# A change to a kernel

A Trainium2 kernel in raw Bass. Each change is traced through the code before it is run; then its result is given, and at the end why.

## The inputs

From the reference program:

~~~python
D_MODEL = 1024
BATCH = 1
SEQ = 512
DEPTH = 2
N_MIXERS = 2
N_CONV_LAYERS = (DEPTH + 1) // 2
N_ATTN_LAYERS = DEPTH // 2
CONV_WIDTH = 3
N_HEADS = 16
HEAD_DIM = D_MODEL // N_HEADS
GRID_W = 64
WIN_H_MAX = 8
WIN_W = 16
D_FF = 4 * D_MODEL
NORM_EPS = 1e-6
kernel_name = "hybrid_shortconv_natten2d_encoder"
_drawn_inputs = setup_inputs
def setup_inputs(seed: int = 0) -> dict:
    key = jax.random.key(seed)
    ks = jax.random.split(key, 16)
    d = D_MODEL
    f32 = jnp.float32
    nrm = lambda k, shp, s: jax.random.normal(k, shp, f32) * s
    return {
        "x": nrm(ks[0], (BATCH, SEQ, d), 1.0),
        "norm_mix": 1.0 + nrm(ks[1], (DEPTH, d), 0.05),
        "conv_w_in": nrm(ks[2], (N_CONV_LAYERS, d, 3 * d), d ** -0.5),
        "conv_w": nrm(ks[3], (N_CONV_LAYERS, CONV_WIDTH, d), CONV_WIDTH ** -0.5),
        "conv_w_out": nrm(ks[4], (N_CONV_LAYERS, d, d), d ** -0.5),
        "attn_w_qkv": nrm(ks[5], (N_ATTN_LAYERS, d, 3 * d), d ** -0.5),
        "attn_rpb": nrm(ks[6], (N_ATTN_LAYERS, N_HEADS, 2 * WIN_H_MAX - 1, 2 * WIN_W - 1), 0.5),
        "attn_w_o": nrm(ks[7], (N_ATTN_LAYERS, d, d), d ** -0.5),
        "norm_mlp": 1.0 + nrm(ks[8], (DEPTH, d), 0.05),
        "mlp_w_up": nrm(ks[9], (DEPTH, d, D_FF), d ** -0.5),
        "mlp_w_down": nrm(ks[10], (DEPTH, D_FF, d), D_FF ** -0.5),
        "norm_final": 1.0 + nrm(ks[11], (d,), 0.05),
    }
def setup_inputs(seed=0):
    import zlib
    import numpy as np
    out = dict(_drawn_inputs(seed))
    spreads = {}
    factors = {}
    for name, (base, spread) in spreads.items():
        noise = np.random.default_rng([zlib.crc32(name.encode()), seed]).standard_normal(out[name].shape)
        drawn = base * np.exp(spread * noise) if base else spread * noise
        out[name] = __import__('jax').numpy.asarray(drawn.astype(out[name].dtype))
    for name, factor in factors.items():
        out[name] = (out[name] * factor).astype(out[name].dtype)
    return out
~~~

## The kernel

This version passes the check below. Parts that the changes do not touch are left out, as marked.

~~~python
import concourse.bass as bass
from concourse import mybir
from contextlib import ExitStack
P = 128
D = 1024
SEQ = 512
KT = D // P
HEADS = 16
HD = D // HEADS
ROWS, GW, WIN = 8, 64, 16
CHUNKS = 4
EPS = 1e-6
MLP_UNITS = 22 + 28 * (CHUNKS - 1)
W_CV = 0
W_B = 16
# ... lines 16 to 22 stand in the diff
SLOTS = 4
X_SLOTS = 4
NORMAL = ("P1", "P2", "P6", "P5", "P7", "P3", "P4")
# ... lines 26 to 33 stand in the diff
STARTS = (0, 1, CHUNKS + 1)
BY_UNIT = (0, 1, CHUNKS + 1)
FIRST_BANK = {"P1": 0, "P6": 0, "P7": 0, "P4": 0, "P5": 2, "P3": 2, "P2": 4}
UP_BANK = {"P1": 6, "P6": 6, "P7": 6, "P4": 6, "P5": 2, "P3": 2, "P2": 0}
X_SLOT_OF = {"P1": 0, "P2": 1, "P6": 2, "P5": 3}
# ... lines 39 to 50 left out
MATRIX = [(W_OUT, LAST, False)]
# ... lines 52 to 58 left out
Y_ROLES = ("Y11", "Y12", "Y21", "Y22")
# ... lines 60 to 66 left out
        elif s in (1, SEQ_ATTN):
# ... lines 68 to 81 left out
KEYS = [(0, 24), (8, 31), (24, 31), (40, 24)]
HALVES = [(0, 1), (3, 2)]
# ... lines 84 to 89 left out
def up_unit(n, m):
    return mlp_first(n, 0) + m
# ... lines 92 to 98 stand in the diff
        return W_OUT + 8 + w - W_V
# ... lines 100 to 105 stand in the diff
def by_block(tc):
    return [t for t in range(N_SECOND) if t not in BY_UNIT].index(tc)
# ... lines 108 to 113 left out
def adds_after(tc, name):
    order = order_of(tc)
# ... lines 116 to 118 left out
def first_bank(tc, name):
    return 2 if name == "P4" and tc in ENDS else FIRST_BANK[name]
def x_index(tc, pos):
# ... lines 122 to 128 stand in the diff
    with ctx:
        def sb(name, shape, dt=f32):
            return ctx.enter_context(nc.sbuf_tensor(name, shape, dt))
        def sem(name):
            return ctx.enter_context(nc.semaphore(name))
        xs = sb("xs", [P, 4, D])
        a_h = sb("a_h", [P, KT, SEQ], f32r)
        a_l = sb("a_l", [P, KT, SEQ], f32r)
# ... lines 137 to 139 left out
        wh_all = sb("w_h", [P, SLOTS, D], f32r)
        wl_all = sb("w_l", [P, SLOTS, D], f32r)
        hx = sb("hx", [P, 8 * D], f32r)
        big = sb("big", [P, 18 * D])
# ... lines 144 to 157 left out
        def second_form(t, w):
            return t[:, w % SLOTS, :].rearrange("p (k n) -> p k n", k=2)
        hraw = big[:, 0:4096].rearrange("p (k t) -> p k t", k=KT)
        S1 = big[:, 4096:5120].rearrange("p (k t) -> p k t", k=4)
        S2 = big[:, 5120:6144].rearrange("p (k t) -> p k t", k=4)
# ... lines 163 to 165 left out
        def block4(ap):
            return ap.rearrange("p (k t) -> p k t", k=4)
# ... lines 168 to 188 left out
        v_tile = [big[:, 6144 + D * t:6144 + D * (t + 1)] for t in range(4)]
# ... lines 190 to 197 left out
        h_h = hx[:, 0:4096].rearrange("p (k t) -> p k t", k=KT)
        h_l = hx[:, 4096:8192].rearrange("p (k t) -> p k t", k=KT)
        h_raw = big[:, 8192:10240].rearrange("p (k t) -> p k t", k=4)
# ... lines 201 to 206 stand in the diff
        def wo_part(name, low):
            if name in ("P5", "P6", "P3"):
                return s_part({"P5": "S1", "P6": "S2", "P3": "S4"}[name], low)
            k, t = {"P1": (0, 256), "P7": (0, 0), "P4": (4, 0), "P2": (4, 256)}[name]
# ... lines 211 to 218 left out
        banks = ctx.enter_context(nc.psum_tensor("bank", [P, 4096], f32))
        bank = [banks[:, 512 * b:512 * b + 512] for b in range(8)]
        def up_pair(name):
            return block4(banks[:, 512 * UP_BANK[name]:512 * UP_BANK[name] + 1024])
        score, tposed, attn_out = [bank[2:4], [bank[1], bank[7]]], bank[4:6], bank[6]
        attn_last = bank[7]
        sums, spread = bank[7][:, 0:4], bank[6]
        def norm_banks(n, half):
# ... lines 227 to 237 stand in the diff
            first, width = (0 if n == 0 else ROWS * KEYS[HALVES[half][0]][1]), ROWS * KEYS[HALVES[half][n]][1]
            return slice(first, first + width)
        def prob_at(half, par_, n):
            at = score_at(half, n)
            offset = par_ * PROB_W // 2
# ... lines 243 to 249 stand in the diff
        xs_in = sem("xs_in")
        par_in = sem("par_in")
        gb_in = sem("gb_in")
        y_first = {role: sem(f"{role}_first") for role in Y_ROLES}
        y_in = {role: sem(f"{role}_in") for role in Y_ROLES}
# ... lines 255 to 272 left out
        w_split = sem("w_split")
        unit_done = sem("unit_done")
        tile_done = sem("tile_done")
        taken = sem("taken")
        chain = sem("chain")
# ... lines 278 to 285 left out
        a_hi = sem("a_hi")
        a_ready = sem("a_ready")
# ... lines 288 to 309 left out
        out_ready = sem("out_ready")
        out_act = sem("out_act")
# ... lines 312 to 319 stand in the diff
        neg_ready = sem("neg_ready")
        exp_done = sem("exp_done")
# ... lines 322 to 332 left out
        s3_hi = sem("s3_hi")
        s3_lo = sem("s3_lo")
# ... lines 335 to 345 stand in the diff
        def tap(n, m):
            return par[:, (5 + n) * KT + m:(5 + n) * KT + m + 1]
        def loaded(q, role):
            return (y_in[role], 16 * q) if q else (y_first[role], 16)
        def source(w):
# ... lines 351 to 356 left out
            role, there, count = {"P1": ("Y11", *loaded(q, "Y11")), "P2": ("Y21", *loaded(q, "Y21")),
# ... lines 358 to 361 left out
        def a_place(n, half):
            return KT + 2 * KT * (n - 1) + KT * half
# ... lines 364 to 367 left out
        def block_count(tc, name):
            order = order_of(tc)
# ... lines 370 to 375 left out
        def _(sp):
            sp.dma_start(par[:], small).then_inc(par_in, 16)
            for k in range(KT):
# ... lines 379 to 396 stand in the diff
                        for t in range(4):
                            sp.dma_start(xs[:, t, :], x_tok[t]).then_inc(xs_in, 16)
            def load_matrix(q, roles=LOAD_ORDER):
                before = {at: role for role, at in ROOMS[q - 1].items()}
                for role in roles:
                    was = before[ROOMS[q][role]]
                    if q == SEQ_ATTN:
                        sp.wait_ge(pv_done, 2 * KT)
                        sp.wait_ge(s_lo["S4"], 2)
                    elif was != "free":
                        sp.wait_ge(w_split, part_end(q - 1, LAST_USE[was]))
# ... lines 408 to 439 left out
        def _(pool):
# ... lines 441 to 466 left out
            for role in LOAD_ORDER:
                pool.dma_start(room[ROOMS[0][role]], blocks[0, Y_ROLES.index(role)]).then_inc(y_first[role], 16)
            pool.dma_start(gb[:], gains).then_inc(gb_in, 16)
            pool.wait_ge(rows_in, 16 * ROWS)
            pool.wait_ge(masked_out, 16 * KT)
            for c in range(WIN):
                for blk in (0, 1, 3):
                    col = WIN * blk + c
                    start = min(max(col - WIN // 2, 0), GW - WIN)
                    at, first = start - KEYS[blk][0], start - col + WIN - 1
# ... lines 477 to 504 stand in the diff
                        pool.dma_start(v_shift[s - 1][HD:P, f], v_tile[s][0:HD, f]).then_inc(v_in, 16)
                    pool.dma_start(v_shift[s][0:HD, f], v_tile[s][HD:P, f]).then_inc(v_in, 16)
# ... lines 507 to 526 left out
        def _(pe):
            def three(dst, sh, sl, mh, ml, start, stop, again=False):
                nc.tensor.matmul(dst, sh, mh, start=start, stop=False, skip_group_check=again)
                nc.tensor.matmul(dst, sh, ml, start=False, stop=False, skip_group_check=again)
                return nc.tensor.matmul(dst, sl, mh, start=False, stop=stop, skip_group_check=again)
            def unit(w, b, half=None, ready=None, ks=range(KT)):
                wh, wl = first_form(wh_all, w), first_form(wl_all, w)
                cols = slice(0, SEQ) if half is None else slice(256 * half, 256 * half + 256)
                pe.wait_ge(w_split, w + 1)
                for k in ks:
                    if ready is not None:
                        pe.wait_ge(a_ready, ready + max(k + 1, 2))
                    last = three(bank[b][:, cols], wh[:, k, :], wl[:, k, :], a_h[:, k, cols], a_l[:, k, cols],
                                 k == 0, k == KT - 1, half is not None)
                if half != 0 and KT - 1 in ks:
                    last.then_inc(unit_done, 1)
# ... lines 543 to 551 left out
            def second(tc):
                order = order_of(tc)
                for pos, name in enumerate(order):
# ... lines 555 to 578 left out
                    xh, xl = x_part(tc, pos, False), x_part(tc, pos, True)
                    def step(k, t):
                        wh, wl = second_form(wh_all, w + k // 2), second_form(wl_all, w + k // 2)
# ... lines 582 to 607 left out
            def up_seven(n, c):
                q = 7 * n + 2 * c
                tb = 3 * n + c - 1
                first, order, _ = MATRIX[q]
                for pos, name in enumerate(order):
# ... lines 613 to 631 left out
                    dst = up_pair(name)
                    for u in range(2):
                        w = first + 2 * pos + u
                        wh, wl = second_form(wh_all, w), second_form(wl_all, w)
# ... lines 636 to 643 left out
            def mlp(n):
# ... lines 645 to 651 left out
                for m in range(4, KT):
                    pe.wait_ge(relu_done, 8 * n + m - 1)
                    unit(up_unit(n, m), up_bank(n, m))
                second(1 + CHUNKS * n)
# ... lines 656 to 676 stand in the diff
                    keys = slice(ROWS * c0, ROWS * (c0 + nk))
                    for q, k in ((q_h, k_h), (q_h, k_l), (q_l, k_h)):
# ... lines 679 to 683 left out
            def prob_transposes(half, j):
                if j == 0:
                    pe.wait_ge(banks_zero, 2)
# ... lines 687 to 697 left out
            def values(half, j):
# ... lines 699 to 707 left out
                for n, b in enumerate(HALVES[half]):
                    for c in range(2):
                        for par_ in range(2):
# ... lines 711 to 713 left out
                            dst = attn_last if j == KT - 1 and half else attn_out
# ... lines 715 to 717 left out
            def o_step(name, k, t):
                w = wo_unit(name) + k // 2
                wh, wl = second_form(wh_all, w), second_form(wl_all, w)
                xh, xl = wo_part(name, False), wo_part(name, True)
# ... lines 722 to 765 left out
            for w in range(5, W_OUT):
                if w < 20:
                    pe.wait_ge(taken, w - 3)
                else:
                    pe.wait_ge(h_ready, w - 19)
# ... lines 771 to 791 stand in the diff
                unit(W_QK + 2 * j + 2, q_bank(j + 1), ks=range(0 if j else 2, KT))
                prob_transposes(0, j)
                pe.wait_ge(s_free, 2 * j + 2)
                unit(W_QK + 2 * j + 3, k_bank(j + 1))
# ... lines 796 to 840 left out
        def _(act):
            def hi(w):
                if w >= W_END:
                    return
                src, there, count = source(w)
                act.wait_ge(there, count)
                act.wait_ge(unit_done, w - 3)
                nc.scalar.activation(wh_all[:, w % SLOTS, :], src, ACT.Copy).then_inc(w_hi, 1)
# ... lines 849 to 885 left out
            def a_round(n, half):
                at = slice(256 * half, 256 * half + 256)
                for k in range(KT):
                    act.wait_ge(tr_done, 8 * (n - 1) + 4 * half + k // 2 + 1)
                    src = bank[norm_banks(n, half)[k // 2]][:, 256 * (k % 2):256 * (k % 2) + 256]
                    nc.scalar.activation(a_h[:, k, at], src, ACT.Copy, scale=gain(n, k)).then_inc(a_hi, 1)
            def x_block(tc, name):
                pos = pos_of(tc, name)
                if name in ("P5", "P6", "P7", "P3"):
                    act.wait_ge(sb_ready, 4 * by_block(tc) + {"P5": 1, "P7": 2, "P6": 3, "P3": 4}[name])
                else:
                    act.wait_ge(xb_ready, 4 * by_block(tc) + {"P4": 1, "P1": 2, "P2": 4}[name])
                if name != "P4" and pos >= 3:
                    act.wait_ge(unit_done, product_end(tc, pos - 3))
# ... lines 900 to 906 stand in the diff
                act.wait_ge(c_relu, 4 * tb + i + 1)
                nc.scalar.activation(dst, dst, ACT.Square).then_inc(xb_ready, 1)
            def up_seven(n, c):
                tb, tc = 3 * n + c - 1, 1 + CHUNKS * n + c
                first = MATRIX[7 * n + 2 * c][0]
                for pos in range(7):
# ... lines 913 to 916 left out
                    act.wait_ge(unit_done, first + 2 * pos + 2)
# ... lines 918 to 925 left out
                    elif pos == 3:
                        nc.scalar.activation(X_BLOCK["X11"], up_pair("P5"), ACT.Copy).then_inc(up_copy, 1)
# ... lines 928 to 933 left out
                    elif pos == 5:
                        act.wait_ge(c_sum, 3 * tb + 3)
                        relu_square(tb, 2, X_BLOCK["X21"], X_BLOCK["X21"])
                    else:
# ... lines 938 to 945 stand in the diff
                for pos in range(7 if n is None else 5):
                    for u in range(2):
                        hi(first + 2 * pos + u + 4)
# ... lines 949 to 955 stand in the diff
                        if pos < 2:
                            x_rest(tc, pos + 4)
                        if pos == pos_of(tc, "P6"):
# ... lines 959 to 964 left out
                act.wait_ge(adds, adds_after(tc, "P3"))
# ... lines 966 to 982 left out
                for t in range(2):
                    act.wait_ge(adds, adds_after(tc, "P7") + t + 1)
                    squares(n, 2 + t, 0)
                    if n == 4:
                        last_root(t)
                        if t == 0:
                            act.wait_ge(xg_ready, 4)
                            nc.scalar.activation(xn[0], xg[0], ACT.Copy, scale=nrm[:, 5, 0:1]).then_inc(out_act, 1)
# ... lines 991 to 995 left out
                    return
# ... lines 997 to 1002 stand in the diff
                for m in range(KT):
                    w = up_unit(n, m)
                    act.wait_ge(unit_done, w + 1)
                    nc.scalar.activation(hraw[:, m, :], bank[up_bank(n, m)][:], ACT.Relu).then_inc(relu_done, 1)
                    hi(w + 4)
                    act.wait_ge(relu_done, 8 * n + m + 1)
                    nc.scalar.activation(hraw[:, m, :], hraw[:, m, :], ACT.Square).then_inc(h_ready, 1)
# ... lines 1010 to 1015 stand in the diff
                for c in range(1, CHUNKS):
                    up_seven(n, c)
                    second(tc + c)
            act.dma_start(raw_all[:, 0:4 * P], wave[0]).then_inc(first_in[0], 16)
# ... lines 1020 to 1022 left out
            nc.scalar.activation(wave_h[:, :, 0, :], stage(0), ACT.Copy).then_inc(piece_hi, 1)
            act.wait_ge(par_in, 16)
            for k in range(KT):
                act.wait_ge(x_in[k], 16)
                nc.scalar.activation(a_h[:, k, :], xT[:, k, :], ACT.Copy, scale=gain(0, k)).then_inc(a_hi, 1)
# ... lines 1028 to 1033 left out
            nc.scalar.activation(wh_all[:, 0, 0:512], raw_all[:, 0:512], ACT.Copy).then_inc(half_hi, 1)
            act.wait_ge(var_ready, 1)
            nc.scalar.activation(tok[:, 1, :], tok[:, 0, :], ACT.Sqrt).then_inc(std_ready, 1)
            act.wait_ge(unit_done, 1)
            nc.scalar.activation(wh_all[:, 0, 512:1024], raw_all[:, 512:1024], ACT.Copy).then_inc(w_hi, 1)
            for w in range(5, W_B + 4):
                hi(w)
            for m in range(KT):
                hi(W_B + m + 4)
# ... lines 1043 to 1073 stand in the diff
                    for par_ in range(2):
                        for n in range(2):
# ... lines 1076 to 1080 left out
                def evacuate(half):
                    act.wait_ge(t_done, 2 * j + (half + 1))
                    nc.scalar.activation(probT[half][:, 0:512], tposed[0][:], ACT.Copy).then_inc(pt_ready, 1)
# ... lines 1084 to 1151 left out
        def _(dve):
            steps = [0]
            def link(instruction):
                steps[0] = steps[0] + 1
                instruction.then_inc(chain, 1)
                dve.wait_ge(chain, steps[0])
            def lo(w):
                if w >= W_END:
                    return
                s = w % SLOTS
                src, _, _ = source(w)
                dve.wait_ge(w_hi, w + 1)
                nc.vector.tensor_tensor(wl_all[:, s, :], src, wh_all[:, s, :].bitcast(f32), ALU.subtract).then_inc(w_split, 1)
# ... lines 1165 to 1168 left out
            def x_first(tc, m):
                count = m + 1 if m < 5 else 3 * m - 9
                rest(tc, m // 4, slice(m % 4, m % 4 + 1), hraw[:, m:m + 1, 0:256], count)
            def x_sums(tc, k):
                count = 7 + 3 * k if k < 3 else 15
# ... lines 1174 to 1198 left out
                    nc.vector.tensor_tensor(room[at["Y12"]], room[at["Y12"]], room[at["Y11"]], ALU.subtract).then_inc(t_sum, 1)
# ... lines 1200 to 1204 left out
                    nc.vector.tensor_tensor(room[at["T2"]], room[at["Y12"]], room[at["Y22"]], ALU.subtract).then_inc(t_sum, 1)
# ... lines 1206 to 1215 left out
                    link(nc.vector.tensor_tensor(t0, t0, u_part("P1", False).bitcast(f32), ALU.subtract))
                elif i == 2:
                    nc.vector.tensor_tensor(t0, t0, u_part("P1", True).bitcast(f32), ALU.subtract).then_inc(in_sum, 1)
# ... lines 1219 to 1232 left out
            def c_add(tb, i):
                dst, name, copied = (("X22", "P2", 1), ("X11", "P7", 3), ("X21", "P3", 2))[i]
# ... lines 1235 to 1255 left out
            def up_seven(n, c):
                q, tb, tc = 7 * n + 2 * c, 3 * n + c - 1, 1 + CHUNKS * n + c
                first = MATRIX[q][0]
# ... lines 1259 to 1288 left out
            def evict(tc, pos):
# ... lines 1290 to 1295 left out
                if tc not in ENDS:
# ... lines 1297 to 1299 left out
                    dst = xs[:, 2 * half:2 * half + 2, 512 * f:512 * f + 512]
# ... lines 1301 to 1348 left out
            def second(tc):
                first, n = second_first(tc), {0: 1, CHUNKS: 2, 2 * CHUNKS: 4}.get(tc)
                order = order_of(tc)
# ... lines 1352 to 1407 left out
                dve.wait_ge(unit_done, first + 14)
                add(at + 1, 3, 0, 3)
                lo(first + 16)
                variance(n, 1)
# ... lines 1412 to 1417 stand in the diff
                for m in range(KT):
                    w = up_unit(n, m)
                    dve.wait_ge(unit_done, w + 1)
# ... lines 1421 to 1509 left out
            for m in range(KT):
                w = W_B + m
                dve.wait_ge(unit_done, w + 1)
                nc.vector.tensor_tensor(hraw[:, m, :], bank[w % 4][:], hraw[:, m, :], ALU.mult).then_inc(h_ready, 1)
# ... lines 1514 to 1520 left out
                if m > 4:
                    x_sums(0, m - 5)
# ... lines 1523 to 1535 stand in the diff
                dve.wait_ge(bias_in[j % 2], 16 * (j // 2 + 1))
                nc.vector.memset(stat[:, half, 2, :], 0.0)
                for par_ in range(2):
                    for n, b in enumerate(HALVES[half]):
                        q = 2 * par_ + n
                        last = nc.vector.tensor_tensor_reduce(
                            out=prob[half][:, prob_at(half, par_, n)], in0=score[half][par_][:, score_at(half, n)],
                            in1=head_bias[j % 2][:, par_, BIAS_AT[b]:BIAS_AT[b] + ROWS * KEYS[b][1]],
                            scale=1.0, scalar=-3e38, op0=ALU.add, op1=ALU.max,
# ... lines 1545 to 1560 left out
            def evacuate(half, j):
                dve.wait_ge(t_done, 2 * j + (half + 1))
                nc.vector.tensor_copy(probT[half][:, 512:1024], tposed[1][:]).then_inc(pt_ready_o, 1)
            def take_q(j):
                dve.wait_ge(qk_hi, 2 * j + 1)
                nc.vector.scalar_tensor_tensor(out=q_l, in0=bank[q_bank(j)][:], scalar=HD ** -0.5, in1=q_h.bitcast(f32),
                                               op0=ALU.mult, op1=ALU.subtract).then_inc(taken, 1)
# ... lines 1568 to 1577 stand in the diff
                                        ALU.subtract).then_inc(hh_lo, 1)
            def s1_sum(k):
                link(nc.vector.tensor_tensor(s_raw["S1"][:, k, :], attn_out[:, 0:256], s_raw["S1"][:, k, :], ALU.add))
            def s2_sum(k):
                return nc.vector.tensor_tensor(s_raw["S2"][:, k, :], s_raw["S2"][:, k, :], s_raw["S1"][:, k, :], ALU.subtract)
# ... lines 1583 to 1585 left out
                nc.vector.tensor_tensor(s_raw["S4"][:, k, :], src[:, 256:512], s_raw["S2"][:, k, :],
                                        ALU.add).then_inc(attn_free, 1)
# ... lines 1588 to 1595 left out
            def input_sums(j):
                if j < 4:
                    dve.wait_ge(raw_h, j + 1)
                    nc.vector.tensor_tensor(s3_room[:, j, :], h_raw[:, j, 0:256], h_raw[:, j, 256:512],
                                            ALU.subtract).then_inc(s3_ready, 1)
                    dve.wait_ge(hh_hi, j + 1)
                    nc.vector.tensor_tensor(h_l[:, j, 256:512], h_raw[:, j, 256:512], h_h[:, j, 256:512].bitcast(f32),
                                            ALU.subtract).then_inc(hh_lo, 1)
                else:
                    h_rest(j, slice(0, 512))
                    s1_sum(j - 4)
                    link(s2_sum(j - 4))
                    s4_sum(j - 4)
            for j in range(KT - 1):
# ... lines 1610 to 1615 stand in the diff
                    input_sums(j - 1)
                normalise(1, j)
                take_q(j + 1)
                lo(W_QK + 2 * j + 6)
# ... lines 1620 to 1694 left out
def kernel(x, norm_mix, conv_w_in, conv_w, conv_w_out, attn_w_qkv, attn_rpb, attn_w_o, norm_mlp,
# ... lines 1696 to 1702 left out
    def wide(w, rows, cols):
        block = w[2 * P * rows:2 * P * (rows + 1), 512 * cols:512 * (cols + 1)]
        return block.reshape(2, P, 512).transpose(1, 0, 2).reshape(P, 1024)
    def quarters(w):
        return [np.concatenate([wide(w, 2 * a, b), wide(w, 2 * a + 1, b)], axis=1) for a in range(2) for b in range(2)]
    w_in, w_qkv = conv_w_in[0], attn_w_qkv[0]
    order = []
    for m in range(KT):
        order += [units(w_in, 0, KT + m), units(w_in, 0, 2 * KT + m)]
# ... lines 1712 to 1738 stand in the diff
    args = [nc.dram_tensor(name, a.shape, mybir.dt.from_np(a.dtype), kind="ExternalInput").ap()
            for name, a in arrays.items()]
    out = nc.dram_tensor("out", (4, P, D), mybir.dt.float32, kind="ExternalOutput").ap()
    encoder(nc, *args, out)
    got = run_bass_kernel_spmd(nc, [arrays], core_ids=[0]).results[0]["out"]
    return np.ascontiguousarray(got.reshape(GW, ROWS, D).transpose(1, 0, 2).reshape(1, SEQ, D))
~~~

## The check

Each version is built for the chip and then run in the instruction-level simulator with its race detector on. The run must end, and the outputs must be finite and agree with the reference within bounds. A version can fail by a data race, a semaphore race, a deadlock, NaN or inf, wrong values, a read of memory that it has not written, or a refusal by the build. The simulator fills memory that was never written with NaN and refuses most reads of bytes that still belong to an earlier tile.

## Change 1, to the kernel above

~~~diff
--- before.py
+++ after.py
@@ -16,7 +16,7 @@
 W_OUT = 24
 W_MLP0 = 38
 W_V = W_MLP0 + MLP_UNITS
-W_QK = W_V + 8
+W_QK = W_V + 14
 W_WO = W_QK + 16
 W_MLP1 = W_WO + 14
 W_END = W_MLP1 + MLP_UNITS
@@ -26,8 +26,10 @@
 LAST = ("P1", "P2", "P5", "P6", "P3", "P7", "P4")
 INNER = ("P1", "P5", "P6", "P2", "P7", "P3", "P4")
 INNER_LAST = ("P1", "P5", "P6", "P2", "P3", "P7", "P4")
+V_UNIT = {"P1": 0, "P2": 2, "P4": 6, "P5": 8, "P6": 10, "P7": 12, "P3": 14}
+V_BANK = {"P1": 4, "P6": 4, "P7": 4, "P2": 6, "P5": 6, "P3": 6, "P4": 0}
 WO_ORDER = ("P1", "P7", "P4", "P6", "P5", "P2", "P3")
-WO_PART = {"P1": "Y11", "P7": "T3", "P4": "T4", "P6": "T2", "P5": "T1", "P2": "Y21", "P3": "Y22"}
+PART = {"P1": "Y11", "P7": "T3", "P4": "T4", "P6": "T2", "P5": "T1", "P2": "Y21", "P3": "Y22"}
 WO_BANK = {"P1": (0, 2), "P6": (0, 2), "P7": (3, 1), "P4": (3, 1), "P5": (7, 4), "P3": (7, 4), "P2": (5, 6)}
 N_SECOND = 1 + 2 * CHUNKS
 ENDS = (0, CHUNKS, 2 * CHUNKS)
@@ -92,7 +94,7 @@
 def ring_of(w):
     if w < W_OUT:
         return w
-    for first, at in ((W_MLP0, W_OUT), (W_MLP1, W_OUT + 46)):
+    for first, at in ((W_MLP0, W_OUT), (W_MLP1, W_OUT + 52)):
         if first <= w < first + 8:
             return at + w - first
     if W_V <= w < W_MLP1:
@@ -100,6 +102,16 @@
     return None
 def wo_unit(name):
     return W_WO + 2 * WO_ORDER.index(name)
+def qk_unit(j, i):
+    return W_QK + 2 * j + i if j else W_V + 4 + i
+def part_of(w):
+    if W_V <= w < W_V + 16 and w - W_V not in (4, 5):
+        at = w - W_V
+        name = [p for p, first in V_UNIT.items() if first == at - at % 2][0]
+        return 0, PART[name], at % 2
+    if W_WO <= w < W_MLP1:
+        return 1, PART[WO_ORDER[(w - W_WO) // 2]], (w - W_WO) % 2
+    return None
 UNIT_OF_RING = [w for w in range(W_END) if ring_of(w) is not None]
 def by_unit(tc):
     return BY_UNIT.index(tc)
@@ -122,7 +134,7 @@
     return X_SLOT_OF.get(order_of(tc)[pos], pos)
 def product_end(tc, pos):
     return second_first(tc) + 2 * pos + 2
-def encoder(nc, x, x_tok, wave, weights, blocks, wo, small, gains, rpb, out):
+def encoder(nc, x, x_tok, wave, weights, blocks, sevens, small, gains, rpb, out):
     f32, f32r = mybir.dt.float32, mybir.dt.float32r
     ALU, ACT = mybir.AluOpType, mybir.ActivationFunctionType
     ctx = ExitStack()
@@ -201,6 +213,19 @@
         s_raw = {"S1": h_raw[:, :, 0:256], "S2": h_raw[:, :, 256:512], "S4": block4(big[:, 14336:15360])}
         s3_room = s_raw["S4"]
         negated = raw_all[:, 4 * D:6 * D]
+        v_raw = [block4(big[:, 14336 + D * i:15360 + D * i]) for i in range(3)]
+        V_SUM = {"S1": v_raw[1], "S2": v_raw[1], "S3": v_raw[0], "S4": v_raw[2]}
+        V_X = {"X11": (0, 0), "X12": (4, 0), "X21": (0, 256), "X22": (4, 256)}
+        def x_quarter(name, low):
+            k, t = V_X[name]
+            return (a_l if low else a_h)[:, k:k + 4, t:t + 256]
+        def v_part(name, low):
+            if name in ("P1", "P2", "P4"):
+                return x_quarter({"P1": "X11", "P2": "X12", "P4": "X22"}[name], low)
+            at = 2 * D * {"P5": 0, "P6": 1, "P7": 2, "P3": 3}[name] + D * low
+            return block4(hx[:, at:at + D])
+        def v_out(half, f):
+            return big[:, 6144 + 2048 * half:8192 + 2048 * half].rearrange("p (t n) -> p t n", t=2)[:, :, 512 * f:512 * f + 512]
         def s_part(name, low):
             k, t = {"S1": (0, 0), "S2": (4, 0), "S4": (0, 256)}[name]
             return (a_l if low else a_h)[:, k:k + 4, t:t + 256]
@@ -227,11 +252,13 @@
             if n == 3:
                 return [(0, 2, 3, 1), (4, 5, 6, 7)][half]
             return [(4, 5, 6, 7), (2, 3, 0, 1)][half]
-        V_BANKS = [(4, 5, 6, 7), (0, 1, 2, 3)]
+        def v_pair(name):
+            b = 512 * V_BANK[name]
+            return banks[:, b:b + 1024].rearrange("p (t n) -> p t n", t=2)
         def q_bank(j):
-            return 0 if j else 7
+            return 0 if j else 2
         def k_bank(j):
-            return 1 if j else 6
+            return 1 if j else 3
         def up_bank(n, m):
             return norm_banks(2 * n + 1, 0)[m] if m < 4 else 6 + m % 2
         def score_at(half, n):
@@ -243,7 +270,7 @@
             return slice(offset + at.start, offset + at.stop)
         rows_dram = nc.dram_tensor("bias_rows", [HEADS, ROWS, 31, ROWS], f32, kind="Internal").ap()
         bias_dram = nc.dram_tensor("bias_tiles", [P, HEADS, BIAS_W], f32, kind="Internal").ap()
-        wo_sums = nc.dram_tensor("wo_sums", [4, P, 2 * D + 16], f32, kind="Internal").ap()[:, :, 0:2 * D]
+        t_dram = [nc.dram_tensor(f"t_sums{i}", [4, P, 2 * D + 16], f32, kind="Internal").ap()[:, :, 0:2 * D] for i in range(2)]
         raw_in = [sem(f"raw_in{s}") for s in range(4)]
         first_in = [sem(f"first_in{k}") for k in range(KT)]
         x_in = [sem(f"x_in{m}") for m in range(KT)]
@@ -312,8 +339,6 @@
         xg_ready = sem("xg_ready")
         xw_ready = sem("xw_ready")
         stored_act = sem("stored_act")
-        v_got = sem("v_got")
-        v_done = sem("v_done")
         banks_zero = sem("banks_zero")
         s_done = sem("s_done")
         s_free = sem("s_free")
@@ -335,11 +360,16 @@
         s2_last = sem("s2_last")
         s_hi = {name: sem(f"{name}_hi") for name in ("S1", "S2", "S4")}
         s_lo = {name: sem(f"{name}_lo") for name in ("S1", "S2", "S4")}
-        wo_in = sem("wo_in")
-        wo_neg = sem("wo_neg")
-        wo_copy = sem("wo_copy")
-        wo_stored = sem("wo_stored")
-        wo_sum = sem("wo_sum")
+        seven_in = sem("seven_in")
+        negatives = sem("negatives")
+        t_copied = sem("t_copied")
+        t_stored = sem("t_stored")
+        t_made = [sem(f"t_made{i}") for i in range(2)]
+        v_copy = sem("v_copy")
+        v_add = sem("v_add")
+        v_sum = sem("v_sum")
+        v_hi = sem("v_hi")
+        v_lo = sem("v_lo")
         qk_hi = sem("qk_hi")
         def gain(n, m):
             return par[:, n * KT + m:n * KT + m + 1]
@@ -379,18 +409,19 @@
                 sp.dma_start(xT[:, k, :], x[k]).then_inc(x_in[k], 16)
                 if k:
                     sp.dma_start(raw_all[:, 4 * P * k:4 * P * (k + 1)], wave[k]).then_inc(first_in[k], 16)
+            plain = [w for w in UNIT_OF_RING if part_of(w) is None]
             def ring_source(r):
                 w = UNIT_OF_RING[r]
-                if not W_WO <= w < W_MLP1:
-                    return weights[r if w < W_WO else r - 14]
-                pos, u = divmod(w - W_WO, 2)
-                part, at = WO_PART[WO_ORDER[pos]], slice(D * u, D * u + D)
-                return wo[Y_ROLES.index(part)][:, at] if part in Y_ROLES else wo_sums[int(part[1]) - 1][:, at]
+                if part_of(w) is None:
+                    return weights[plain.index(w)]
+                i, part, u = part_of(w)
+                at = slice(D * u, D * u + D)
+                return sevens[i, Y_ROLES.index(part)][:, at] if part in Y_ROLES else t_dram[i][int(part[1]) - 1][:, at]
             def load_ring(first, last):
                 for r in range(first, last):
                     sp.wait_ge(w_split, UNIT_OF_RING[r - 4] + 1)
-                    if UNIT_OF_RING[r] == W_WO:
-                        sp.wait_ge(wo_sum, 16 * 4)
+                    if UNIT_OF_RING[r] in (W_V, W_WO):
+                        sp.wait_ge(t_made[0 if UNIT_OF_RING[r] == W_V else 1], 16 * 4)
                     sp.dma_start(raw_all[:, D * (r % 4):D * (r % 4 + 1)], ring_source(r)).then_inc(raw_in[r % 4], 16)
                     if r == 16:
                         sp.wait_ge(ssq_added, KT - 1)
@@ -477,28 +508,42 @@
                     dst = bias_dram[8 * c:8 * c + 8, :, BIAS_AT[blk] + 8 * at:BIAS_AT[blk] + 8 * at + 128]
                     src = rows_dram[:, :, first:first + WIN, :].rearrange("h r c k -> r h (c k)")
                     pool.dma_start(dst, src).then_inc(tiles_in, 16)
-            pool.dma_start(negated, wo[0]).then_inc(wo_in, 16)
-            for t, role in ((0, "Y12"), (2, "Y11"), (3, "Y21")):
-                pool.dma_start(wo_sums[t], wo[Y_ROLES.index(role)]).then_inc(wo_copy, 16)
-            pool.wait_ge(wo_copy, 16 * 3)
-            pool.wait_ge(wo_neg, 1)
-            pool.dma_start(wo_sums[0], negated, accum_op=ALU.add).then_inc(wo_sum, 16)
-            pool.wait_ge(wo_sum, 16)
-            pool.dma_start(negated, wo[3]).then_inc(wo_in, 16)
+            def negative_in(i, role):
+                pool.dma_start(negated, sevens[i, Y_ROLES.index(role)]).then_inc(seven_in, 16)
+            def t1_made(i):
+                pool.wait_ge(negatives, 2 * i + 1)
+                pool.dma_start(t_dram[i][0], negated, accum_op=ALU.add).then_inc(t_made[i], 16)
+                pool.wait_ge(t_made[i], 16)
+            def t2_made(i):
+                pool.wait_ge(negatives, 2 * i + 2)
+                pool.dma_start(t_dram[i][1], negated).then_inc(t_stored, 16)
+                pool.wait_ge(t_stored, 16 * (i + 1))
+                pool.dma_start(t_dram[i][1], t_dram[i][0], accum_op=ALU.add).then_inc(t_made[i], 16)
+            def t34_made(i):
+                pool.wait_ge(t_made[i], 16 * 2)
+                for t in (2, 3):
+                    pool.dma_start(t_dram[i][t], t_dram[i][1], accum_op=ALU.add).then_inc(t_made[i], 16)
+            negative_in(0, "Y11")
+            for i in range(2):
+                for t, role in ((0, "Y12"), (2, "Y11"), (3, "Y21")):
+                    pool.dma_start(t_dram[i][t], sevens[i, Y_ROLES.index(role)]).then_inc(t_copied, 16)
+            pool.wait_ge(t_copied, 16 * 6)
+            t1_made(0)
+            negative_in(0, "Y22")
+            t2_made(0)
+            negative_in(1, "Y11")
+            t34_made(0)
             add_sums(0)
-            pool.wait_ge(wo_neg, 2)
-            pool.dma_start(wo_sums[1], negated).then_inc(wo_stored, 16)
-            pool.wait_ge(wo_stored, 16)
-            pool.dma_start(wo_sums[1], wo_sums[0], accum_op=ALU.add).then_inc(wo_sum, 16)
-            pool.wait_ge(wo_sum, 16 * 2)
-            for t in (2, 3):
-                pool.dma_start(wo_sums[t], wo_sums[1], accum_op=ALU.add).then_inc(wo_sum, 16)
+            t1_made(1)
+            negative_in(1, "Y22")
+            t2_made(1)
+            t34_made(1)
             for q in range(1, SEQ_ATTN):
                 add_sums(q)
             pool.wait_ge(w_split, second_first(CHUNKS) + 14)
             pool.memset(v_shift[3][HD:P, :], 0.0).then_inc(shift_zero, 1)
             for half in range(2):
-                pool.wait_ge(v_got, 4 * (half + 1))
+                pool.wait_ge(v_add, 3 + half)
                 f = slice(512 * half, 512 * half + 512)
                 for s in range(4):
                     if s:
@@ -656,21 +701,22 @@
                 for c in range(1, CHUNKS):
                     up_seven(n, c)
                     second(1 + CHUNKS * n + c)
-            def values_unit(w, tiles, banks, ready):
-                wh, wl = second_form(wh_all, w), second_form(wl_all, w)
-                pe.wait_ge(w_split, w + 1)
-                i = (w - W_V) % 4
-                for j in range(2):
-                    k = 2 * i + j
-                    if ready is not None:
-                        pe.wait_ge(a_ready, ready + max(k + 1, 4))
-                    for t in tiles:
-                        last = three(bank[banks[t]][:], a_h[:, k, P * t:P * t + P], a_l[:, k, P * t:P * t + P],
-                                     wh[:, j, :], wl[:, j, :], k == 0, k == KT - 1)
-                return last
+            def v_blocks(name, ks):
+                xh, xl = v_part(name, False), v_part(name, True)
+                for k in ks:
+                    w = W_V + V_UNIT[name] + k // 2
+                    wh, wl = second_form(wh_all, w), second_form(wl_all, w)
+                    pe.wait_ge(w_split, w + 1)
+                    for t in range(2):
+                        last = three(bank[V_BANK[name] + t][:], xh[:, k, P * t:P * t + P], xl[:, k, P * t:P * t + P],
+                                     wh[:, k % 2, :], wl[:, k % 2, :], k == 0 and name in ("P1", "P2", "P4", "P5"), k == 3, True)
+                    if k % 2:
+                        last.then_inc(unit_done, 1)
             def scores(half, j):
                 if half == 0:
                     pe.wait_ge(taken, 16 + 2 * (j + 1))
+                elif j == 0:
+                    pe.wait_ge(v_add, 4)
                 pe.wait_ge(s_free, 2 * j)
                 for n, b in enumerate(HALVES[half]):
                     c0, nk = KEYS[b]
@@ -771,21 +817,32 @@
                 unit(w, w % 4)
             second(0)
             mlp(0)
-            for i in range(3):
-                values_unit(W_V + i, (0, 1), V_BANKS[0], a_place(2, 0))
+            pe.wait_ge(a_ready, a_place(2, 0) + 4)
+            v_blocks("P1", range(4))
+            pe.wait_ge(a_ready, a_place(2, 0) + KT)
+            v_blocks("P2", range(2))
             transposes(2, 1)
-            values_unit(W_V + 3, (0, 1), V_BANKS[0], a_place(2, 0)).then_inc(v_done, 1)
-            for i in range(4):
-                values_unit(W_V + i, (2, 3), V_BANKS[0], a_place(2, 1)).then_inc(unit_done, 1)
-            for i in range(4, 8):
-                values_unit(W_V + i, range(4), V_BANKS[1], None).then_inc(unit_done, 1)
-            pe.wait_ge(v_got, 4)
-            unit(W_QK, q_bank(0))
-            unit(W_QK + 1, k_bank(0))
-            pe.wait_ge(v_got, 8)
-            unit(W_QK + 2, q_bank(1), ks=range(2))
+            v_blocks("P2", range(2, 4))
+            unit(qk_unit(0, 0), q_bank(0), ready=a_place(2, 1))
+            unit(qk_unit(0, 1), k_bank(0))
+            v_blocks("P4", range(4))
+            pe.wait_ge(v_add, 1)
+            pe.wait_ge(v_lo, 1)
+            v_blocks("P5", range(4))
+            pe.wait_ge(v_copy, 1)
+            pe.wait_ge(v_lo, 2)
+            v_blocks("P6", range(4))
+            pe.wait_ge(v_copy, 4)
+            pe.wait_ge(v_lo, 3)
+            v_blocks("P7", range(4))
+            pe.wait_ge(v_copy, 3)
+            pe.wait_ge(v_lo, 4)
+            v_blocks("P3", range(4))
             for j in range(KT - 1):
                 scores(0, j)
+                if j == 0:
+                    pe.wait_ge(v_copy, 2)
+                    unit(qk_unit(1, 0), q_bank(1), ks=range(2))
                 scores(1, j)
                 if j:
                     pe.wait_ge(taken, 16 + 2 * j + 1)
@@ -900,7 +957,7 @@
                 nc.scalar.activation(x_part(tc, pos, False), block_source(tc, pos), ACT.Copy).then_inc(xb_hi, 1)
             def in_round(n, i):
                 act.wait_ge(in_sum, 4 * n + i + 1)
-                act.wait_ge(wo_stored, 16)
+                act.wait_ge(t_stored, 16 * 2)
                 nc.scalar.activation(u_part(IN_ORDER[i], False), sum_raw[(1, 0, 1, 0)[i]], ACT.Copy).then_inc(in_hi, 1)
             def relu_square(tb, i, src, dst):
                 nc.scalar.activation(dst, src, ACT.Relu).then_inc(c_relu, 1)
@@ -938,8 +995,8 @@
                         relu_square(tb, 3, up_pair("P4"), X_BLOCK["X12"])
                         x_block(tc, "P6")
             def negate(i):
-                act.wait_ge(wo_in, 16 * (i + 1))
-                nc.scalar.activation(negated, negated, ACT.Copy, scale=-1.0).then_inc(wo_neg, 1)
+                act.wait_ge(seven_in, 16 * (i + 1))
+                nc.scalar.activation(negated, negated, ACT.Copy, scale=-1.0).then_inc(negatives, 1)
             def second(tc):
                 first, n = second_first(tc), {0: 1, CHUNKS: 2, 2 * CHUNKS: 4}.get(tc)
                 order = order_of(tc)
@@ -949,7 +1006,7 @@
                         if (pos, u) == (0, 0) and tc in BY_UNIT:
                             x_sums(tc, 3)
                     if tc == 0 and pos == 2:
-                        negate(1)
+                        negate(2)
                     if tc in BY_UNIT:
                         if tc and pos == 4:
                             in_round((tc - 1) // CHUNKS, 2)
@@ -997,6 +1054,8 @@
                 root(n, 1)
                 hi(first + 17)
                 normalised(n, 2)
+                if n == 2:
+                    hi(first + 18)
                 a_round(n, 1)
             def mlp(n):
                 tc = 1 + CHUNKS * n
@@ -1010,6 +1069,8 @@
                     x_first(tc, m)
                     if m > 4:
                         x_sums(tc, m - 5)
+                    if n == 0 and m == 1:
+                        negate(3)
                     if m in (5, 6):
                         in_round(n, m - 5)
                 second(tc)
@@ -1043,31 +1104,46 @@
                 x_first(0, m)
                 if m > 4:
                     x_sums(0, m - 5)
-                if m == 3:
-                    negate(0)
+                if m in (0, 4):
+                    negate(m // 4)
             second(0)
             mlp(0)
-            for i in range(8):
-                hi(W_V + i + 4)
-                if i in (0, 3, 7):
-                    half = 0 if i < 7 else 1
-                    for t in ((0, 1) if i == 0 else (2, 3) if i == 3 else range(4)):
-                        if i == 0:
-                            act.wait_ge(v_done, 1)
-                        else:
-                            act.wait_ge(unit_done, W_V + i + 1)
-                        nc.scalar.activation(v_tile[t][:, 512 * half:512 * half + 512], bank[V_BANKS[half][t]][:],
-                                             ACT.Copy).then_inc(v_got, 1)
             def round_q(j):
-                act.wait_ge(unit_done, W_QK + 2 * j + 1)
+                act.wait_ge(unit_done, qk_unit(j, 0) + 1)
                 nc.scalar.activation(q_h, bank[q_bank(j)][:], ACT.Copy, scale=HD ** -0.5).then_inc(qk_hi, 1)
             def round_k(j):
-                act.wait_ge(unit_done, W_QK + 2 * j + 2)
+                act.wait_ge(unit_done, qk_unit(j, 1) + 1)
                 nc.scalar.activation(k_h, bank[k_bank(j)][:], ACT.Copy).then_inc(qk_hi, 1)
+            def v_got(name, half, f):
+                act.wait_ge(unit_done, W_V + V_UNIT[name] + 2)
+                nc.scalar.activation(v_out(half, f), v_pair(name), ACT.Copy).then_inc(v_copy, 1)
+            def v_round(i):
+                act.wait_ge(v_sum, i + 1)
+                nc.scalar.activation(v_part(("P5", "P6", "P7", "P3")[i], False), V_SUM[("S1", "S2", "S3", "S4")[i]],
+                                     ACT.Copy).then_inc(v_hi, 1)
+            hi(W_V + 5)
+            v_got("P1", 0, 0)
+            hi(W_V + 6)
+            hi(W_V + 7)
+            v_round(0)
             round_q(0)
-            hi(W_QK + 4)
+            hi(W_V + 8)
             round_k(0)
-            hi(W_QK + 5)
+            hi(W_V + 9)
+            v_round(1)
+            hi(W_V + 10)
+            hi(W_V + 11)
+            v_got("P4", 1, 0)
+            v_round(2)
+            hi(W_V + 12)
+            hi(W_V + 13)
+            v_got("P5", 1, 1)
+            v_round(3)
+            hi(W_V + 14)
+            hi(W_V + 15)
+            v_got("P6", 0, 1)
+            for w in range(W_V + 16, W_V + 20):
+                hi(w)
             for j in range(KT):
                 def exps(half):
                     act.wait_ge(neg_ready, 2 * j + (half + 1))
@@ -1412,6 +1488,8 @@
                 inverse_rms(n, 1)
                 normalised(n, 3)
                 lo(first + 17)
+                if n == 2:
+                    lo(first + 18)
                 a_rest(n, 1)
             def mlp(n):
                 tc = 1 + CHUNKS * n
@@ -1523,13 +1601,6 @@
             dve.wait_ge(xs_in, 16 * 4)
             second(0)
             mlp(0)
-            for i in range(8):
-                if i == 4:
-                    dve.wait_ge(v_got, 4)
-                    for b in tposed:
-                        nc.vector.memset(b[:], 0.0).then_inc(banks_zero, 1)
-                if i:
-                    lo(W_V + i + 3)
             def soft_scores(half, j):
                 done = 2 * j + (half + 1)
                 dve.wait_ge(s_done, done)
@@ -1568,10 +1639,55 @@
             def take_k(j):
                 dve.wait_ge(qk_hi, 2 * j + 2)
                 nc.vector.tensor_tensor(k_l, bank[k_bank(j)][:], k_h.bitcast(f32), ALU.subtract).then_inc(taken, 1)
+            def v_plus(name, half, f, count):
+                dve.wait_ge(unit_done, W_V + V_UNIT[name] + 2)
+                dve.wait_ge(v_copy, count)
+                dst = v_out(half, f)
+                nc.vector.tensor_tensor(dst, v_pair(name), dst, ALU.add).then_inc(v_add, 1)
+            def x_raw(i, name):
+                link(nc.vector.tensor_tensor(v_raw[i], x_quarter(name, False).bitcast(f32),
+                                             x_quarter(name, True).bitcast(f32), ALU.add))
+            def v_rest(i):
+                dve.wait_ge(v_hi, i + 1)
+                name = ("P5", "P6", "P7", "P3")[i]
+                nc.vector.tensor_tensor(v_part(name, True), V_SUM[("S1", "S2", "S3", "S4")[i]],
+                                        v_part(name, False).bitcast(f32), ALU.subtract).then_inc(v_lo, 1)
+            lo(W_V + 5)
+            dve.wait_ge(a_ready, a_place(2, 1) + KT)
+            x_raw(0, "X21")
+            x_raw(1, "X22")
+            nc.vector.tensor_tensor(v_raw[1], v_raw[0], v_raw[1], ALU.add).then_inc(v_sum, 1)
+            lo(W_V + 6)
+            v_plus("P2", 0, 0, 1)
+            v_rest(0)
+            lo(W_V + 7)
+            x_raw(2, "X11")
             take_q(0)
-            lo(W_QK + 3)
+            dve.wait_ge(v_lo, 1)
+            nc.vector.tensor_tensor(v_raw[1], v_raw[2], v_raw[1], ALU.subtract).then_inc(v_sum, 1)
+            lo(W_V + 8)
             take_k(0)
-            lo(W_QK + 4)
+            nc.vector.tensor_tensor(v_raw[0], v_raw[0], v_raw[2], ALU.subtract).then_inc(v_sum, 1)
+            lo(W_V + 9)
+            v_rest(1)
+            dve.wait_ge(v_sum, 3)
+            x_raw(2, "X12")
+            lo(W_V + 10)
+            nc.vector.tensor_tensor(v_raw[2], v_raw[2], v_raw[1], ALU.add).then_inc(v_sum, 1)
+            lo(W_V + 11)
+            v_rest(2)
+            lo(W_V + 12)
+            v_rest(3)
+            for w in range(W_V + 13, W_V + 16):
+                lo(w)
+            v_plus("P7", 1, 1, 3)
+            v_plus("P7", 1, 0, 3)
+            dve.wait_ge(v_add, 3)
+            for b in tposed:
+                nc.vector.memset(b[:], 0.0).then_inc(banks_zero, 1)
+            lo(W_V + 16)
+            lo(W_V + 17)
+            v_plus("P3", 0, 1, 4)
             def h_rest(j, at, src=attn_out):
                 dve.wait_ge(hh_hi, j + 1 + at.start // 256)
                 nc.vector.tensor_tensor(h_l[:, j, at], src[:, at], h_h[:, j, at].bitcast(f32),
@@ -1610,6 +1726,8 @@
                 soft_scores(0, j)
                 soft_scores(1, j)
                 normalise(0, j)
+                if j == 0:
+                    lo(W_QK + 4)
                 lo(W_QK + 2 * j + 5)
                 evacuate(0, j)
                 if j:
@@ -1712,27 +1830,26 @@
     order += [units(w_in, 0, m) for m in range(KT)]
     order += [units(mlp_w_up[0], 0, m) for m in range(KT)]
     w_v = w_qkv[:, 2 * D:]
-    order += [wide(w_v, i, b) for b in range(2) for i in range(4)]
     for j in range(KT):
         order += [units(w_qkv, 0, j), units(w_qkv, 0, KT + j)]
     order += [units(mlp_w_up[1], 0, m) for m in range(KT)]
     weights = np.stack(order)
     wave = np.stack(order[:4]).reshape(4, P, KT, P).transpose(2, 1, 0, 3).reshape(KT, P, 4 * P)
-    sevens = [conv_w_out[0]]
+    halved = [conv_w_out[0]]
     for n in range(2):
         for c in range(CHUNKS):
             if c:
                 up = mlp_w_up[n][:, D * c:D * (c + 1)]
-                sevens.append(np.concatenate([up[:, 512:], up[:, :512]], axis=1))
-            sevens.append(mlp_w_down[n][D * c:D * (c + 1)])
-    blocks = np.stack([np.stack(quarters(w)) for w in sevens])
+                halved.append(np.concatenate([up[:, 512:], up[:, :512]], axis=1))
+            halved.append(mlp_w_down[n][D * c:D * (c + 1)])
+    blocks = np.stack([np.stack(quarters(w)) for w in halved])
     x_tok = x[0].reshape(ROWS, GW, D).transpose(1, 0, 2).reshape(4, P, D)
     x_t = x[0].reshape(ROWS, GW, D).transpose(2, 1, 0).reshape(KT, P, SEQ)
     vectors = [norm_mix[0], norm_mlp[0], norm_mix[1], norm_mlp[1], norm_final, *conv_w[0]]
     small = np.stack(vectors).reshape(8, KT, P).transpose(2, 0, 1).reshape(P, 8 * KT)
     gains = np.broadcast_to(norm_final, (P, D))
     arrays = {"x": x_t, "x_tok": x_tok, "wave": wave, "weights": weights, "blocks": blocks,
-              "wo": np.stack(quarters(attn_w_o[0])), "small": small,
+              "sevens": np.stack([np.stack(quarters(w)) for w in (w_v, attn_w_o[0])]), "small": small,
               "gains": gains, "rpb": attn_rpb[0].transpose(0, 2, 1)}
     arrays = {name: np.ascontiguousarray(a) for name, a in arrays.items()}
     nc = bacc.Bacc("TRN2", target_bir_lowering=False, num_devices=1, dynamic_dma_scratch_size=8192)
~~~

### Trace

1. The hunks, in order.
- Constants: `W_QK = W_V + 14`, `V_UNIT`, `V_BANK`, `PART`.
- `ring_of`: `W_OUT + 52`.
- `qk_unit`, `part_of`; the parameter `sevens`.
- Views: `v_raw` (big 14336 to 17408), `V_SUM`, `x_quarter`, `v_part` (all of hx), `v_out`.
- Banks: `v_pair`; q and k of head pair 0 go to banks 2 and 3.
- DRAM `t_dram`; semaphores renamed, with `v_copy`, `v_add`, `v_sum`, `v_hi`, `v_lo` added.
- SP: `ring_source`, wait on `t_made`.
- Pool: T sums for two matrices; shift waits on `v_add`.
- PE: `v_blocks` replaces `values_unit`.
- ACT: four `negate` calls, `t_stored` at 32, an extra `hi(first + 18)`, the V sequence.
- DVE: extra `lo`, V sums, moved `lo(W_QK + 4)`.
- Host: `weights` loses V, `sevens` gains it.

2. Unit numbers. `MLP_UNITS` = 22 + 84 = 106, so `W_V` = 144, `W_QK` = 158, `W_WO` = 174, `W_MLP1` = 188. V takes 144-147 and 150-159; pair 0 of q, k takes 148, 149. `qk_unit(1,0)` = 160 = W_V + 16, so 158 and 159 (P3) collide with nothing. The ring has 44 units from W_V to W_MLP1 plus 8 before: 52. `plain` skips the part units, and the host order q0, k0, q1, ... matches. Closed.

3. Is the algebra right? Pool makes T1 = Y12 - Y11, "T2" = T1 - Y22, "T3" = Y11 + T2 = Y12 - Y22, "T4" = Y21 + T2. DVE makes S1 = X21 + X22, then X11 - S1, then X21 - X11, then X12 + (X11 - S1). The second and third S and T are both negated, so P6 and P7 keep their sign; T4 is negated, so P4 is added.
- Upper left: copy P1, add P2.
- Upper right: copy bank 4 after P6 (P1 + P6), add bank 6 after P3 (P5 + P3).
- Lower left: copy P4, add bank 4 after P7.
- Lower right: copy P5, add bank 4 after P7.
All four are the Winograd results. `v_out(half, f)` puts tiles 2*half and 2*half + 1 at their `v_tile` addresses.

4. PSUM groups. `k == 0 and name in ("P1", "P2", "P4", "P5")` starts banks 4/5, 6/7, 0/1, 6/7; P6, P7 and P3 add. The Trainium skill (PSUM) says a start clears bits over the bank and that a matmul without it adds where the bit is set. P6 runs on banks 4/5 after P1 with no start between. P5 restarts 6/7 only after `pe.wait_ge(v_add, 1)`, so P2 has been read. Closed.

5. Are the banks free at first use? Transposes of norm 2 use (4,5,6,7), then (2,3,0,1), by the printed return. P1 waits `a_place(2, 0) + 4` = 28: four k's, two per bank, so 4 and 5 are drained. P2 waits 32: 6 and 7 too. `unit(qk_unit(0, 0), q_bank(0), ready=a_place(2, 1))` waits at least +2 before bank 2, and +8 by its end, so banks 3, 0 and 1 are free for k and P4.

6. Reads against later writes.
- P6 waits `v_copy` 1 (P1 copied); P7 waits `v_copy` 4 (P6 copied); P3 waits `v_copy` 3 (P5 copied).
- `v_plus("P7", 1, 1, 3)` needs the P5 copy, the third; the order is P1, P4, P5, P6.
- `scores(0,0)` on banks 2/3 waits `taken` 18, which is after take_q and take_k.
- `unit(qk_unit(1, 0), ...)` on bank 0 waits `v_copy` 2, the P4 copy.
- `scores(1,0)` on banks 1 and 7 waits `v_add` 4, behind P3's read.
- The memset of 4/5 waits `v_add` 3. Could ACT still be copying P6 there? P7's unit_done came after PE waited `v_copy` 4, so no.

7. V operand chain on DVE. `x_raw` ends in `link`, so each sum sees finished inputs. v_raw[1] is overwritten after `dve.wait_ge(v_lo, 1)`; v_lo 1 follows v_hi 1, so ACT has read it too. v_raw[2] is refilled after `v_sum` 3, by when both its readers are done. v_raw[0] changes while v_raw[1] holds S2; `v_rest(1)` reads only v_raw[1]. `v_round(2)` reads v_raw[0] after v_sum 3, and `v_rest(3)` follows v_hi 4. Closed.

8. Slot deadlock? `hi(w)` waits unit_done w - 3.
- `hi(W_V+4)` in second needs P1's first unit, which needs only the first half of a_ready. ACT has passed `normalised(n, 2)` by then.
- `hi(W_V+7)` needs P2 complete, which needs transposes(2,1), fed by `normalised(n, 3)` on DVE ahead of `lo(first + 18)`.
- `v_round(0)` needs v_sum 1, after DVE's `lo(W_V+5)` and its own a_rest.
- `hi(W_V+12)` needs P5's first unit: lo(W_V+8), v_lo 1 and v_add 1, all issued on DVE before any wait on hi(W_V+12).
- `hi(W_V+14)` needs P6: lo(W_V+10), v_lo 2.
- `hi(W_V+16)` needs P7: v_copy 4 just issued, v_lo 3, lo(W_V+12).
- `hi(W_V+19)` = hi(W_QK+5) needs P3 done, v_lo 4, lo(W_V+15).
No cycle. The lo sequence runs W_V+4 ... W_V+17 = W_QK+3, then `lo(W_QK + 4)` at j == 0, then W_QK + 5: no gap and no repeat.

9. T sums. seven_in reaches 16, 32, 48, 64 for negate(0..3). Each reload of `negated` follows a wait on t_made or t_stored that covers its last reader. t_made[i] reaches 16 + 16 + 32 = 64, the SP wait. The DRAM accumulate into `t_dram[i][1]` waits its store, and T3/T4 wait t_made 32. t_copied is 6 * 16.
Could negate(3) in mlp(0) at m == 1 hang? It needs Pool past add_sums(0), whose products second(0) has already consumed. negate(2) needs only negate(1). Closed. `in_round` at m == 5 waits t_stored 32, after negate(3) on the same engine.

10. Pool's shift: at half 0, v_add 3 covers both results of columns 0-511 (adds 1 and 3); at half 1, v_add 4 covers adds 2 and 4.

11. Overlap of regions. hx is read by PE through P3 and first rewritten for attention output later. v_round(0) comes after `hi(W_V+7)`, hence after second(CHUNKS)'s products. v_raw[0] shares bytes with `s3_room`, used only in the head loop. What else lies at 15360-17408, and whether `xn` meets the now earlier P1 copy into v_tile 0/1, stands in omitted lines; nothing printed shows a conflict.

12. Legality: ACT and DVE write f32r as the splits do; each V add takes one PSUM input; GpSimd issues the accumulates, as the skill's DMA page requires; no SBUF tensor is added.

13. Weighing: no printed line yields a fault. The riskiest new access is P7 adding into banks 4/5 while ACT copies P1 + P6, closed by `pe.wait_ge(v_copy, 4)`. What remains open is the hidden layout beside v_raw. The forecast is a pass, with a data race there as the alternative.

Verdict before the run: it passes the check (chance of passing: 70 in 100).

### Result

The version passed the check. It also gave the right result on a Trainium2 chip.

## Why change 1 passed

A near version failed with a data race:

~~~text
RaceCondition: Single-core race (core 0)
READ(a_l) without proper synchronization with prior op WRITE(a_l) which is DVE instruction #503, but this READ is only synchronized with DVE instructions through #500.
[cut]
~~~

From that version to this one:

~~~diff
--- before.py
+++ after.py
@@ -1654,4 +1654,5 @@
                                         v_part(name, False).bitcast(f32), ALU.subtract).then_inc(v_lo, 1)
             lo(W_V + 5)
+            dve.wait_ge(a_ready, a_place(2, 1) + KT)
             x_raw(0, "X21")
             x_raw(1, "X22")
~~~

The change gives DVE a new read. `x_raw` takes `x_quarter(name, True)`, a quarter of `a_l`, shortly after the same engine, in `a_rest(n, 1)`, has written the second token half of it. `lo(W_V + 5)` stands between and waits `w_hi`, an ACT count that says nothing of DVE's own late writes. What keeps the read right is `dve.wait_ge(a_ready, a_place(2, 1) + KT)`: 8 + 16 + 8 + 8 = 40.

Without that line the near version failed: a READ of `a_l` followed DVE write #503 but was ordered with DVE only through #500. The message names neither the reader nor its call. The pair is likely `x_raw(0, "X21")` against a write of `a_rest(2, 1)`, whose body is left out. The `link` inside `x_raw` waits after the sum, so it cannot protect what that sum reads.

The Trainium skill's VectorE page gives the deciding rule: the DRAIN does not make a same-engine read-after-write safe, and a semaphore does. The message applies it. `x_raw(2, "X11")`, later on the queue, lies under the same wait. The passing version ran right on a chip; no chip run of the near version is shown.

The trace in hindsight. The forecast was right. Steps 3, 6, 8 and 9 decided it, and their counts hold on recounting. Step 7 gives too little reason where it says "`x_raw` ends in `link`, so each sum sees finished inputs": `link` waits after the instruction, and the `a_l` inputs of `x_raw(0, "X21")` are finished only because of the `a_ready` wait at 40, which no step names. Step 8 put `v_round(0)` after DVE's "own a_rest" as order, without asking about completion. The pass settles, for the simulator, step 11's open layout beside `v_raw`. Step 11, and step 9's remark that `second(0)` has consumed the sums of `add_sums(0)`, rested on left-out lines.

To carry over. When a change makes VectorE read a buffer that it has itself just written, look for a semaphore wait before the first read that covers VectorE's own last write; a wait placed after the reading instruction does not count.
